# A change to a kernel

A Trainium2 kernel in Tile. Each change is traced through the code before it is run; then its result is given, and at the end why.

## The inputs

From the reference program:

~~~python
D_MODEL = 1024
BATCH = 1
SEQ = 256
DEPTH = 2
GRID_W = 64
CTX_LEN = 256
H_A = 4
DK_A = 128
DV_A = 128
CONV_K = 5
GDN_CHUNK = 64
HQ_B = 8
HKV_B = 2
GROUP_B = HQ_B // HKV_B
DH_B = 64
WINDOW = 128
WIN_BLOCK = 128
ROPE_BASE = 10000.0
H_C = 4
DK_C = 128
DV_C = 128
HGRN_CHUNK = 64
N_GROUPS = 4
EXPERTS_PER_GROUP = 8
N_EXPERTS = N_GROUPS * EXPERTS_PER_GROUP
TOP_K_IN_GROUP = 2
D_EXPERT = 512
MOE_BLOCK = 128
N_BRANCH = 3
DEEPNORM_ALPHA = (2 * DEPTH) ** 0.25
DEEPNORM_BETA = (8 * DEPTH) ** -0.25
LN_EPS = 1e-5
RMS_EPS = 1e-6
L2_EPS = 1e-6
MASK_VALUE = -1e30
F_FLOOR = 1e-30
A_QKV = 2 * H_A * DK_A + H_A * DV_A
IN_SIZES = (A_QKV, 2 * H_A, 2 * H_A, H_A * DV_A,
            HQ_B * DH_B, HKV_B * DH_B, HKV_B * DH_B,
            H_C * DK_C, 2 * H_C * DK_C, H_C * DV_C, H_C * DV_C,
            N_BRANCH * D_MODEL)
D_IN = sum(IN_SIZES)
IN_SPLIT_POINTS = tuple(int(v) for v in np.cumsum(IN_SIZES)[:-1])
F32 = jnp.float32
~~~

The reference program's inputs, by name, type and shape:

~~~text
x: float32 [1, 256, 1024]
c: float32 [1, 1024]
ctx: float32 [1, 256, 1024]
c_ctx: float32 [1024]
w_mod: float32 [2, 1024, 6144]
b_mod: float32 [2, 6144]
w_in: float32 [2, 1024, 8464]
conv_a: float32 [2, 5, 1536]
gdn_a_log: float32 [2, 2, 4]
gdn_dt_bias: float32 [2, 2, 4]
gdn_norm_w: float32 [2, 128]
attn_sink: float32 [2, 8]
hgrn_lb_logits: float32 [2, 2, 512]
hgrn_norm_w: float32 [2, 128]
w_branch_a: float32 [2, 512, 1024]
w_branch_b: float32 [2, 512, 1024]
w_branch_c: float32 [2, 512, 1024]
w_out: float32 [2, 1024, 1024]
ln1_g: float32 [2, 1024]
ln1_b: float32 [2, 1024]
ln2_g: float32 [2, 1024]
ln2_b: float32 [2, 1024]
w_group: float32 [2, 1024, 4]
b_group: float32 [2, 4]
w_router: float32 [2, 1024, 32]
b_router: float32 [2, 32]
w1: float32 [2, 32, 1024, 512]
w3: float32 [2, 32, 1024, 512]
w2: float32 [2, 32, 512, 1024]
~~~

## The kernel

This version passes the check below. Parts that the changes do not touch are left out, as marked.

~~~python
import math
from contextlib import ExitStack
import numpy as np
import concourse.bass as bass
import concourse.tile as tile
from concourse import mybir
from concourse.bass import ds
from concourse._compat import with_exitstack
F32 = mybir.dt.float32
F32R = mybir.dt.float32r
BF16 = mybir.dt.bfloat16
I32 = mybir.dt.int32
AF = mybir.ActivationFunctionType
OP = mybir.AluOpType
AX = mybir.AxisListType
PSUM = bass.MemoryType.PSUM
DRAM = bass.MemoryType.DRAM
P = 128
D = 1024
KD = D // P
T = 512
NB = T // P
CTX = 256
NLAYER = 2
NH = 4
HID = 512
NE = 32
NG = 4
# ... lines 29 to 36 left out
ALPHA = (2 * NLAYER) ** 0.25
LN_EPS, RMS_EPS, L2_EPS = 1e-5, 1e-6, 1e-6
ORDER = ((0, 1, 2, 3), (1, 0, 3, 2))
LEVELS = (64, 32, 16, 8, 4, 2, 1)
RB = 64
N_CST = 5
CST_NAMES = ("ident", "ui", "li", "us", "ls")
def shape_constants():
# ... lines 45 to 54 stand in the diff
    inv = (np.float32(10000.0) ** (-np.arange(quarter, dtype=np.float32) / np.float32(quarter))).astype(np.float32)
    ang_r = (t // 64).astype(np.float32)[None, :] * inv[:, None]
    ang_c = (t % 64).astype(np.float32)[None, :] * inv[:, None]
    cos = np.concatenate([np.cos(ang_r)] * 2 + [np.cos(ang_c)] * 2, 0)
    sin = np.concatenate([-np.sin(ang_r), np.sin(ang_r), -np.sin(ang_c), np.sin(ang_c)], 0)
# ... lines 60 to 65 left out
def backbone(ctx: ExitStack, tc: tile.TileContext, a, out, dbg=None, upto=None):
    nc = tc.nc
    dbg = dbg or {}
    def dump(name, src):
        if name in dbg:
            nc.sync.dma_start(dbg[name], src)
    const = ctx.enter_context(tc.tile_pool(name="const", bufs=1))
    wpool = ctx.enter_context(tc.tile_pool(name="wpool", bufs=4))
    dram = ctx.enter_context(tc.tile_pool(name="dscr", bufs=1, space=DRAM))
    psum = ctx.enter_context(tc.tile_pool(name="psum", bufs=1, space=PSUM))
# ... lines 76 to 81 stand in the diff
    ones = const.tile([P, P], F32, name="ones")
    nc.vector.memset(ones, 1.0)
    X = const.tile([P, NB, D], F32, name="X")
    def transpose(o, i):
        nc.tensor.transpose(o, i, ident[:i.shape[0], :i.shape[0]])
    def rsqrt(pool, y, x, n, tag):
        t = pool.tile([P, n], F32, name="rq_t", tag="sm", bufs=6)
        h = pool.tile([P, n], F32, name="rq_h", tag="sm", bufs=6)
        nc.vector.tensor_scalar(y.bitcast(I32), x.bitcast(I32), 1, None, op0=OP.arith_shift_right)
        nc.vector.tensor_scalar(y.bitcast(I32), y.bitcast(I32), -1.0, float(0x5f3759df), op0=OP.mult, op1=OP.add)
        nc.vector.tensor_scalar(h, x, -0.5, None, op0=OP.mult)
        for _ in range(3):
            nc.vector.tensor_mul(t, y, y)
            nc.vector.tensor_mul(t, t, h)
# ... lines 96 to 101 stand in the diff
        return wpool.tile([P, 1024], F32, tag="raw", name=name)
    def split_unit(kt, pieces):
        n = sum(cn for p in pieces for _, cn in p)
        hr, lr = [wtile(x)[:, :kt * n].bitcast(F32R).rearrange("p (k c) -> p k c", k=kt) for x in ("whi", "wlo")]
        off = 0
        for piece in pieces:
# ... lines 108 to 119 left out
    def cols_unit(src, c0, n, kt=KD):
        w = 1024 // kt
        return split_unit(kt, [[col_load(src, c, min(w, c0 + n - c))] for c in range(c0, c0 + n, w)])
    work = []
    state = {"unit": None}
    def enqueue(name, prepare, computes):
        u = {"name": name, "prepare": prepare, "w": None}
        for i, f in enumerate(computes):
            work.append((u, i == 0, f))
# ... lines 129 to 133 left out
        for _ in range(min(n, len(work))):
# ... lines 135 to 145 left out
    def mm3(ps, st, mv, kt):
        for k in range(kt):
            mm(ps, st[0](k), mv[0](k), start=(k == 0), stop=False)
            mm(ps, st[0](k), mv[1](k), start=False, stop=False)
            mm(ps, st[1](k), mv[0](k), start=False, stop=(k == kt - 1))
    modT = [const.tile([P, 6, 2, KD], F32, name=f"modT{i}") for i in range(NLAYER)]
# ... lines 152 to 159 stand in the diff
            th = pool.tile([16, P], F32, name="cth")
            nc.scalar.activation(th, r, AF.Tanh, scale=0.5)
            nc.vector.scalar_tensor_tensor(th, th, 1.0, r, op0=OP.add, op1=OP.mult)
            nc.vector.tensor_scalar(th, th, 0.5, None, op0=OP.mult)
# ... lines 164 to 167 left out
            for i in range(NLAYER):
                b = pool.tile([6 * KD, P], F32, name="bm", tag="bm")
                nc.sync.dma_start(b, a["b_mod"][i].rearrange("(v p) -> v p", p=P))
                ps = ps_tile([P, 512])
                transpose(ps[:, :6 * KD], b)
# ... lines 173 to 185 stand in the diff
            if k == KD - 1:
                finish()
        def finish():
            row = modp.tile([P, 256], F32, name="row", tag="row")
            nc.vector.tensor_copy(row, hold["ps"])
            if v in mod_d[l]:
                for j in range(4):
                    nc.scalar.dma_start(mod_d[l][v][:, j * 256:(j + 1) * 256], row[32 * j:32 * j + 2, :])
                return
            ps = ps_tile([P, 2, P])
            for x in range(2):
                transpose(ps[:, x], row[:, x * P:(x + 1) * P])
            for s in range(2):
                nc.vector.tensor_add(modT[l][:, v, s].rearrange("p (j x) -> p x j", x=2),
                                     ps.rearrange("p x (j m) -> p x j m", m=32)[:, :, :, s],
                                     bmT[l][:, v].rearrange("p (j x) -> p x j", x=2))
        return [lambda k=k: step(k) for k in range(KD)]
    modp = ctx.enter_context(tc.tile_pool(name="modrow", bufs=1))
    background = []
    def bg(n):
        for _ in range(min(n, len(background))):
            background.pop(0)()
# ... lines 208 to 216 left out
    def lower_bounds():
        with tc.tile_pool(name="lbp", bufs=1) as pool:
            lg = pool.tile([2, 3, HID], F32, name="lg")
            nc.sync.dma_start(lg[:, 0:2], a["hgrn_lb_logits"])
            nc.vector.tensor_max(lg[:, 2], lg[:, 0], lg[:, 1])
            for i in range(2):
                nc.vector.tensor_sub(lg[:, i], lg[:, i], lg[:, 2])
                nc.scalar.activation(lg[:, i], lg[:, i], AF.Exp)
            nc.vector.tensor_add(lg[:, 2], lg[:, 0], lg[:, 1])
            nc.vector.reciprocal(lg[:, 2], lg[:, 2])
# ... lines 227 to 238 stand in the diff
    mod_prepare()
    for v in (0, 1):
# ... lines 241 to 248 stand in the diff
        blocks = range(q0 // P, NB)
        nq = T - q0
        yD = [dram.tile([HID, T], F32, name=f"yD{l}_{i}") for i in range(3)]
        gD = dram.tile([HID, T], F32, name=f"gaD{l}")
# ... lines 253 to 257 left out
        mgD = dram.tile([3 * D, T], F32, name=f"mgD{l}")
        aD = [[dram.tile([P, NH * P], F32, name=f"aD{l}_{d}_{c}") for c in range(NB)] for d in range(2)]
        proj = ExitStack()
# ... lines 261 to 272 stand in the diff
            mm3(ps, (lambda k: hr[:, k, off:off + n], lambda k: lr[:, k, off:off + n]),
                (lambda k: hTr[:, 0, k, t0:], lambda k: hTr[:, 1, k, t0:]), KD)
        def proj_tok(unit, n, b, ps):
            hr, lr = unit
            tk = slice(b * P, (b + 1) * P)
            mm3(ps, (lambda k: hTr[:, 0, k, tk], lambda k: hTr[:, 1, k, tk]),
                (lambda k: hr[:, k, :n], lambda k: lr[:, k, :n]), KD)
        def bulk_T(name, col_units, dst, t0, silu=False):
            def compute(unit, off, r0):
                ps = ps_tile([P, T], "pj")
                proj_T(unit, off, P, t0, ps[:, t0:])
                st = stage.tile([P, T], F32, name="st", tag="st")
# ... lines 285 to 297 left out
        def bulk_tok(name, c0, n, dst):
            def compute(unit, u, bp):
                ps = ps_tile([P, 512], "pj")
                for b in range(2):
                    proj_tok(unit, 256, bp + b, ps[:, b * 256:(b + 1) * 256])
                st = stage.tile([P, 2, 256], F32, name="st", tag="st")
# ... lines 304 to 318 left out
        pa = A.enter_context(tc.tile_pool(name=f"A{l}", bufs=1))
# ... lines 320 to 341 left out
        ps = ps_tile([P, 512])
# ... lines 343 to 347 left out
            ps = ps_tile([P, T], "pj")
# ... lines 349 to 407 left out
            ps = ps_tile([P, T], "pj")
# ... lines 409 to 463 left out
        def chunk_decay(d, c):
# ... lines 465 to 469 left out
            E = tmp([P, NH, P])
# ... lines 471 to 473 left out
        for c in range(NB):
            with_q = c * P >= q0
            tk = slice(c * P, (c + 1) * P)
# ... lines 477 to 485 left out
            for d in range(2):
                E = E_next
# ... lines 488 to 493 left out
                if with_q:
                    at = tmp([P, NH, P])
                    for hp in range(2):
                        nc.vector.tensor_mul(at[:, 2 * hp:2 * hp + 2], kk[hp][:, :, 1], E[:, 2 * hp:2 * hp + 2])
                    nc.scalar.dma_start(aD[d][c].rearrange("p (h i) -> p h i", h=NH), at)
                fill()
        dump(f"kT{l}", kT)
# ... lines 501 to 507 stand in the diff
            nc.vector.tensor_copy(c1[Q[q], FW], Pm[Q[q], FW, Q[q]])
            nc.vector.transpose(c1[Q[q], BW], Pm[Q[q], BW, Q[q]])
        b1 = sv([P, 32, 32], "b1")
# ... lines 511 to 515 left out
        for r in range(30, -1, -1):
            n = 31 - r
            tv = tt[:, :n * n].rearrange("p (c m) -> p c m", m=n)
# ... lines 519 to 530 left out
        ps = ps_tile([P, 16, 32])
# ... lines 532 to 538 left out
        nc.scalar.activation(w32, ps, AF.Copy, scale=-1.0)
# ... lines 540 to 553 left out
        L_, R_ = slice(0, 32), slice(32, 64)
# ... lines 555 to 562 left out
        for lo, hi in ((0, 1), (2, 3)):
# ... lines 564 to 584 left out
        def finish_a(s):
            n8 = [P, 2, NH]
            bs = slice(2 * s, 2 * s + 2)
            tk = slice(s * CTX, (s + 1) * CTX)
# ... lines 589 to 594 left out
            t = pa.tile(n8, F32, name="on", tag="sm", bufs=6)
# ... lines 596 to 619 left out
        for st in range(NB):
# ... lines 621 to 625 left out
            if outp and st // 2 not in oaccs:
                oaccs[st // 2] = pa.tile([P, 2, NH, P], F32, name="oacc", tag="oacc", bufs=1)
            oc = lambda c: oaccs[c // 2][:, c % 2]
            R = [None, None]
# ... lines 630 to 698 left out
        B = ExitStack()
        pb = B.enter_context(tc.tile_pool(name=f"B{l}", bufs=1))
        qk = pb.tile([P, 5, T], F32, name="qk")
        nc.sync.dma_start(qk[:, 0:4, q0:], bD[0:HID, q0:].rearrange("(g p) t -> p g t", p=P))
        nc.sync.dma_start(qk[:, 4], bD[HID:HID + P])
        vT = pb.tile([P, T], F32, name="vT")
        nc.sync.dma_start(vT, bD[HID + P:HID + 2 * P])
        rope = pb.tile([P, 2, CTX], F32, name="rope")
# ... lines 707 to 712 stand in the diff
        ps = ps_tile([P, NB, P])
        for b in range(NB):
            transpose(ps[:, b], vT[:, b * P:(b + 1) * P])
        nc.vector.tensor_copy(vtok, ps)
        rot = pb.tile([P, 5, CTX], F32, name="rot")
# ... lines 718 to 724 left out
        def scores(qb, g):
# ... lines 726 to 732 left out
            mx, ngm, es, den = [sm[:, i] for i in range(4)]
# ... lines 734 to 761 left out
            yp = ps_tile([P, P], "pj")
# ... lines 763 to 786 left out
        C = ExitStack()
        pc = C.enter_context(tc.tile_pool(name=f"C{l}", bufs=1))
        lf = pc.tile([P, NB, 1024], F32, name="lf")
# ... lines 790 to 796 stand in the diff
        for c in range(NB):
            nc.sync.dma_start(lf[:, c], cfD[c * P:(c + 1) * P])
            nc.sync.dma_start(vC[:, c].rearrange("p h d -> p (h d)"), ciD[c * P:(c + 1) * P])
        def ct(shape, name, bufs=2):
            return pc.tile(shape, F32, name=name, tag=name, bufs=bufs)
# ... lines 802 to 817 left out
        b0 = blocks[0]
        nblk = len(blocks)
        heads = {}
        def head_begin(h):
            H = heads[h] = {}
# ... lines 823 to 850 left out
        def head_states(h):
            H = heads[h]
# ... lines 853 to 868 left out
        def level_decays(h, i):
            H = heads[h]
            E = H["E", i] = ct([P, 2, T], "E", 3)
            hb = (LEVELS + (0,))[i]
# ... lines 873 to 875 left out
            sh = [P, nq // (2 * hb), hb]
# ... lines 877 to 885 left out
        def level_products(h, i):
            H = heads[h]
            E = H["E", i]
            hb = (LEVELS + (0,))[i]
            right = H["qc"]
            if hb:
                right = E[:, 1]
                nc.gpsimd.tensor_mul(E[:, 1, q0:], E[:, 1, q0:], H["qc"][:, q0:])
# ... lines 894 to 912 stand in the diff
            for c in blocks:
                tk = slice(c * P, (c + 1) * P)
                adds = [(H["qd"][:, d, tk], H["Sc"][:, d, ORDER[d].index(c) - 1])
# ... lines 916 to 928 left out
        def head_store(h):
            H = heads.pop(h)
# ... lines 931 to 961 left out
                fill()
        C.close()
        if upto == "C":
# ... lines 965 to 986 stand in the diff
        mgr = pm.tile([P, 2, KD, nq], F32R, name="mg")
        Y_ = ExitStack()
        py = Y_.enter_context(tc.tile_pool(name=f"Y{l}", bufs=1, side="right"))
# ... lines 990 to 998 left out
        def branch_unit(br, u):
# ... lines 1000 to 1002 left out
            def load(dst):
                for half in range(2):
                    nc.sync.dma_start(dst[64 * half:64 * half + 64],
                                      w[256 * half:256 * half + 256, u * 256:(u + 1) * 256].rearrange(
                                          "(g p) c -> p g c", p=64))
            return split_unit(4, [[(load, 256)]])
        acc = {}
        def branch_compute(w, br, u, o):
# ... lines 1011 to 1014 left out
            ps = ps_tile([P, T], "pj")
# ... lines 1016 to 1020 left out
            dst = gt if br else acc[cg]
            nc.vector.scalar_tensor_tensor(dst, gt, 1.0, ps[:, :nq], op0=OP.add, op1=OP.mult)
            if br:
                nc.gpsimd.tensor_add(acc[cg], acc[cg], gt)
            if br == 2:
                nc.scalar.activation(mgr[:, 0, cg], acc[cg], AF.Copy)
                nc.vector.tensor_sub(mgr[:, 1, cg], acc[cg], mgr[:, 0, cg])
# ... lines 1028 to 1036 stand in the diff
        proj.close()
        dump(f"Y{l}", None)
        need("Y")
        Y_.close()
# ... lines 1041 to 1060 stand in the diff
            else:
# ... lines 1062 to 1067 stand in the diff
            for _ in range(n):
                load_piece(slots.pop(0))
        ew_tile = lambda: ew.tile([P, 2048], F32, name="we", tag="w")
        def out_compute(w, u, bp):
            hr, lr = w
            cs = slice(u * 256, (u + 1) * 256)
            ps = ps_tile([P, 2, 256], "pj")
            for i in range(2):
                tk = slice((bp + i) * P - q0, (bp + i + 1) * P - q0)
                mm3(ps[:, i], (lambda k: mgr[:, 0, k, tk], lambda k: mgr[:, 1, k, tk]),
                    (lambda k: hr[:, k], lambda k: lr[:, k]), KD)
            t = pz.tile([P, 2, 256], F32, name="ot", tag="ot", bufs=3)
            nc.vector.scalar_tensor_tensor(t, ps, 0.5, g1[bp // 2][:, cs][:, None, :].to_broadcast([P, 2, 256]),
# ... lines 1081 to 1094 stand in the diff
        if upto == f"M{l}":
# ... lines 1096 to 1105 stand in the diff
        wgt = pe.tile([P, 2, nb], F32, name="wgt")
        pos = pe.tile([P, 2, nb], F32, name="pos")
        posi = pe.tile([P, 2, nb], I32, name="posi")
        cnt_i = pe.tile([1, 2, NE], I32, name="cnt_i")
        R_ = ExitStack()
        pr = R_.enter_context(tc.tile_pool(name=f"R{l}", bufs=1, side="right"))
        wr = pr.tile([P, KD, NG + NE], F32, name="wr")
        nc.sync.dma_start(wr[:, :, 0:NG], a["w_group"][l].rearrange("(k p) c -> p k c", p=P))
        nc.sync.dma_start(wr[:, :, NG:], a["w_router"][l].rearrange("(k p) c -> p k c", p=P))
# ... lines 1115 to 1138 stand in the diff
            mx = pr.tile([P, nb], F32, name="mxi", tag="sm", bufs=8)
            nc.vector.tensor_reduce(m, vals, axis=AX.X, op=OP.max)
            nc.vector.tensor_tensor(eq, vals, m[:, :, None].to_broadcast(shp), OP.is_equal)
            nc.vector.tensor_mul(eq, eq, rk[:, None, :n].to_broadcast(shp))
            nc.vector.tensor_reduce(mx, eq, axis=AX.X, op=OP.max)
            nc.vector.tensor_tensor(oh, eq, mx[:, :, None].to_broadcast(shp), OP.is_equal)
        def sml(name):
            return pr.tile([P, nb], F32, name=name, tag="sm", bufs=8)
# ... lines 1147 to 1157 stand in the diff
        pen = pr.tile([P, nb, NG], F32, name="pen")
        nc.vector.tensor_scalar(pen, ohg, 1.0, 1e30, op0=OP.subtract, op1=OP.mult)
        nc.vector.tensor_mul(ml4, lg[:, :, NG:].rearrange("p b (g e) -> p b g e", g=NG),
                             ohg[:, :, :, None].to_broadcast(s4))
        nc.vector.tensor_add(ml4, ml4, pen[:, :, :, None].to_broadcast(s4))
        oh = [pr.tile([P, nb, NE], F32, name=f"oh{i}") for i in range(2)]
# ... lines 1164 to 1176 stand in the diff
        for b in range(nb):
            for bb in range(b):
                mm(prk[:, b], b16[:, 1], asg[:, bb], start=(bb == 0), stop=False)
            mm(prk[:, b], b16[:, 0], asg[:, b], start=(b == 0), stop=True)
# ... lines 1181 to 1191 left out
        nc.vector.tensor_copy(cnt_i, cs_[0:1])
        pall = pr.tile([P, nb, NE], F32, name="pall")
        nc.vector.tensor_add(pall, prk, cs_[:, 1][:, None, :].to_broadcast([P, nb, NE]))
        for i in range(2):
# ... lines 1196 to 1243 stand in the diff
                    for f in range(2):
                        mm(ph[f * RB:(f + 1) * RB, i], xt[:, k], w(k)[:, f * 256:(f + 1) * 256],
                           start=(k == 0), stop=(k == KD - 1))
            hd = px.tile([P, 256], F32, name="hd")
            nc.scalar.activation(hd, ph[:, 0], AF.Silu)
            nc.vector.tensor_mul(hd, hd, ph[:, 1])
            pt = ps_tile([P, 2, P])
            for j in range(2):
                transpose(pt[:, j], hd[:, j * P:(j + 1) * P])
            hh = px.tile([P, 2, P], F32, name="hh")
            nc.vector.tensor_copy(hh, pt)
            py = ps_tile([P, 512])
            for f in range(2):
                for j in range(2):
                    k = 2 * f + j
                    for dh in range(2):
                        mm(py[dh * RB:(dh + 1) * RB], hh[:, j, f * RB:(f + 1) * RB], w2(k)[:, dh * 512:(dh + 1) * 512],
                           start=(k == 0), stop=(k == 3))
            yo = px.tile([P, 512], F32, name="yo")
            nc.scalar.activation(yo, py, AF.Copy)
            for dh in range(2):
                st_ = nc.gpsimd.dma_start(ysD[ds(off, RB), dh * 512:(dh + 1) * 512], yo[dh * RB:(dh + 1) * RB])
# ... lines 1266 to 1307 stand in the diff
def kernel(**inputs):
    import concourse.bacc as bacc
    from concourse.bass_utils import run_bass_kernel_spmd
# ... lines 1311 to 1313 left out
    aps = {k.split("_", 1)[1]: nc.dram_tensor(k, v.shape, mybir.dt.from_np(v.dtype), kind="ExternalInput").ap()
           for k, v in arrays.items()}
# ... lines 1316 to 1320 left out
~~~

## The check

Each version is built for the chip and then run in the instruction-level simulator with its race detector on. The run must end, and the outputs must be finite and agree with the reference within bounds. A version can fail by a data race, a semaphore race, a deadlock, NaN or inf, wrong values, a read of memory that it has not written, or a refusal by the build. The simulator fills memory that was never written with NaN and refuses most reads of bytes that still belong to an earlier tile. Tile gives a tile its slot at its first write; tiles of one tag take their slots in the order in which the code first writes them, while other ready work may be reordered; a deadlock over slots is found when the kernel is built.

## Change 1, to the kernel above

~~~diff
--- before.py
+++ after.py
@@ -45,10 +45,8 @@
     p = np.arange(P)[:, None]
     f = np.arange(P)[None, :]
     cst = np.stack([p == f, p <= f, p >= f, p < f, p > f], 1).astype(np.float32)
-    lv = []
-    for hb in LEVELS[1:]:
-        lv.append((p // (2 * hb) == f // (2 * hb)) & (p // hb != f // hb))
-    lv.append(p == f)
+    p, f = p % 32, np.arange(32)[None, :]
+    lv = [(p // (2 * hb) == f // (2 * hb)) & (p // hb != f // hb) for hb in LEVELS[3:]] + [p == f]
     lvm = np.stack(lv, 1).astype(np.int32)
     t = np.arange(256)
     quarter = 16
@@ -76,6 +74,7 @@
     def ps_tile(shape, tag="mx", name="ps"):
         return psum.tile(shape, F32, tag=tag, name=name, bufs={"pj": 3, "mx": 4, "md": 1}[tag])
     mm = nc.tensor.matmul
+    Q = [slice(32 * q, 32 * q + 32) for q in range(4)]
     cst = const.tile([P, N_CST, P], F32, name="cst")
     nc.sync.dma_start(cst, a["cst"])
     ident, ui, li, us, ls = [cst[:, i] for i in range(N_CST)]
@@ -96,6 +95,10 @@
             nc.vector.scalar_tensor_tensor(y, t, 1.5, y, op0=OP.add, op1=OP.mult)
     def bcast_rows(dst, src_row):
         nc.sync.dma_start(dst, src_row.partition_broadcast(P))
+    def load_row(pool, name, src):
+        t = pool.tile([P, D], F32, name=name)
+        bcast_rows(t, src)
+        return t
     def wtile(name="w"):
         return wpool.tile([P, 2048], F32, tag="hl", name=name)
     def rtile(name="raw"):
@@ -152,8 +155,15 @@
     bmT = [const.tile([P, 6, KD], F32, name=f"bmT{i}") for i in range(NLAYER)]
     mod_d = [{v: dram.tile([2, D], F32, name=f"mod_d{i}_{v}") for v in (2, 5)} for i in range(NLAYER)]
     sT = const.tile([P, KD, 32], F32, name="sT")
+    lnT = const.tile([P, 4, NLAYER, KD], F32, name="lnT")
     def mod_prepare():
         with tc.tile_pool(name="modp", bufs=1) as pool:
+            r = pool.tile([4 * NLAYER * KD, P], F32, name="lnr")
+            for i, n in enumerate(("ln1_g", "ln1_b", "ln2_g", "ln2_b")):
+                nc.sync.dma_start(r[i * NLAYER * KD:(i + 1) * NLAYER * KD], a[n].rearrange("l (k p) -> (l k) p", p=P))
+            ps = ps_tile([P, 512])
+            transpose(ps[:, :4 * NLAYER * KD], r)
+            nc.vector.tensor_copy(lnT.rearrange("p n l k -> p (n l k)"), ps[:, :4 * NLAYER * KD])
             r = pool.tile([16, P], F32, name="cr")
             nc.sync.dma_start(r[0:8], a["c_ctx"].rearrange("(k p) -> k p", p=P))
             nc.sync.dma_start(r[8:16], a["c"].rearrange("b (k p) -> (b k) p", p=P))
@@ -173,13 +183,18 @@
                 nc.vector.tensor_copy(bmT[i].rearrange("p v k -> p (v k)"), ps[:, :6 * KD])
                 for v in (1, 4):
                     nc.vector.tensor_scalar(bmT[i][:, v], bmT[i][:, v], 1.0, None, op0=OP.add)
-    def mod_steps(l, v):
+    def mod_steps(l, v, ahead=0):
         hold = {}
+        def load(k):
+            if k < KD and k not in hold:
+                hold[k] = rtile("wmod")
+                nc.sync.dma_start(hold[k], a["w_mod"][l, k * P:(k + 1) * P, v * D:(v + 1) * D])
         def step(k):
             if k == 0:
                 hold["ps"] = ps_tile([P, 256], "md")
-            w = rtile("wmod")
-            nc.sync.dma_start(w, a["w_mod"][l, k * P:(k + 1) * P, v * D:(v + 1) * D])
+            for i in range(ahead + 1):
+                load(k + i)
+            w = hold[k]
             for j in range(4):
                 mm(hold["ps"][32 * j:32 * j + 32, :], sT[:, k, :], w[:, j * 256:(j + 1) * 256],
                    start=(k == 0), stop=(k == KD - 1))
@@ -227,12 +242,38 @@
             nc.vector.tensor_mul(lg[:, 0], lg[:, 1], lg[:, 2])
             nc.vector.tensor_scalar(lg[:, 1], lg[:, 0], -1.0, 1.0, op0=OP.mult, op1=OP.add)
             nc.scalar.dma_start(lbD.rearrange("x d h -> d x h"), lg[:, 0:2])
-    def modulated_T(dst, l, vsh, vsc, s, b0, nb, k):
+    def scale_shift(l, vsh, norm=None):
+        sc, sh = modT[l][:, vsh + 1], modT[l][:, vsh]
+        if norm is None:
+            return sc, sh
+        nl, i = norm
+        t = const.tile([P, 2, 2, KD], F32, name=f"ss{l}_{vsh}")
+        full = [P, 2, KD]
+        nc.gpsimd.tensor_mul(t[:, 0], sc, lnT[:, i, nl][:, None, :].to_broadcast(full))
+        nc.gpsimd.tensor_mul(t[:, 1], sc, lnT[:, i + 1, nl][:, None, :].to_broadcast(full))
+        nc.gpsimd.tensor_add(t[:, 1], t[:, 1], sh)
+        return t[:, 0], t[:, 1]
+    def x_T(b0, nb, k):
         ps = ps_tile([P, 512])
         for b in range(nb):
             transpose(ps[:, b * P:(b + 1) * P], X[:, b0 + b, k * P:(k + 1) * P])
-        nc.scalar.activation(dst, ps[:, :nb * P], AF.Identity, bias=modT[l][:, vsh, s, k:k + 1],
-                             scale=modT[l][:, vsc, s, k:k + 1])
+        return ps[:, :nb * P]
+    def normalise(pool, bs):
+        n = len(bs)
+        mv = pool.tile([P, n, 2], F32, name="bmv", tag="bmv", bufs=2)
+        ve, r = [pool.tile([P, n], F32, name="bve", tag="bve", bufs=4) for _ in range(2)]
+        for i, b in enumerate(bs):
+            st = pool.tile([P, 2, 6], F32, name="bst", tag="bst", bufs=2)
+            for j in range(2):
+                nc.vector.bn_stats(st[:, j], X[:, b, j * 512:(j + 1) * 512])
+            nc.vector.bn_aggr(mv[:, i], st)
+        nc.vector.tensor_scalar(ve, mv[:, :, 1], LN_EPS, None, op0=OP.add)
+        rsqrt(pool, r, ve, n, "l")
+        for i, b in enumerate(bs):
+            nc.vector.tensor_scalar(X[:, b], X[:, b], mv[:, i, 0:1], r[:, i:i + 1], op0=OP.subtract, op1=OP.mult)
+    def affine(eng, b, g_row, b_row):
+        eng.tensor_mul(X[:, b], X[:, b], g_row)
+        eng.tensor_add(X[:, b], X[:, b], b_row)
     for b in range(2):
         nc.sync.dma_start(X[:, b], a["ctx"][0, b * P:(b + 1) * P])
         nc.sync.dma_start(X[:, 2 + b], a["x"][0, b * P:(b + 1) * P])
@@ -241,8 +282,8 @@
         for f in mod_steps(0, v):
             f()
     lower_bounds()
-    for i, v in [(0, 2), (0, 3), (0, 4), (0, 5)] + [(1, v) for v in range(6)]:
-        background += mod_steps(i, v)
+    for v in range(2, 6):
+        background += mod_steps(0, v)
     for l in range(NLAYER):
         need_ctx = l < NLAYER - 1
         q0 = 0 if need_ctx else CTX
@@ -261,12 +302,15 @@
         hpool = proj.enter_context(tc.tile_pool(name=f"hT{l}", bufs=1))
         stage = proj.enter_context(tc.tile_pool(name=f"stage{l}", bufs=3))
         hTr = hpool.tile([P, 2, KD, T], F32R, name="hT")
+        ssc, ssh = scale_shift(l, 0, (l - 1, 2) if l else None)
         for s in range(2):
             for k in range(KD):
                 tk = slice(s * CTX, s * CTX + CTX)
+                ps = x_T(2 * s, 2, k)
                 ht = stage.tile([P, CTX], F32, name="ht", tag="st")
-                modulated_T(ht, l, 0, 1, s, 2 * s, 2, k)
-                nc.vector.tensor_copy(hTr[:, 0, k, tk], ht)
+                sc_, sh_ = ssc[:, s, k:k + 1], ssh[:, s, k:k + 1]
+                nc.scalar.activation(ht, ps, AF.Identity, bias=sh_, scale=sc_)
+                nc.scalar.activation(hTr[:, 0, k, tk], ps, AF.Identity, bias=sh_, scale=sc_)
                 nc.vector.tensor_sub(hTr[:, 1, k, tk], ht, hTr[:, 0, k, tk])
         def proj_T(unit, off, n, t0, ps):
             hr, lr = unit
@@ -501,7 +545,6 @@
         dump(f"Pm{l}", Pm)
         def sv(shape, name):
             return pa.tile(shape, F32, name=name, tag="sv", bufs=4)
-        Q = [slice(32 * q, 32 * q + 32) for q in range(4)]
         FW, BW = slice(0, 16), slice(16, 32)
         c1 = sv([P, 32, 32], "c1")
         for q in range(4):
@@ -707,6 +750,10 @@
         nc.sync.dma_start(rope, a["rope"])
         win = pb.tile([P, 2, CTX], F32, name="win")
         nc.sync.dma_start(win, a["win"])
+        if l:
+            lng, lnb = load_row(pb, "lng2", a["ln2_g"][l - 1]), load_row(pb, "lnb2", a["ln2_b"][l - 1])
+            for b in range(NB):
+                affine(nc.gpsimd, b, lng, lnb)
         sink = pb.tile([P, 8], F32, name="sink")
         bcast_rows(sink, a["attn_sink"][l])
         vtok = pb.tile([P, NB, P], F32, name="vtok")
@@ -790,7 +837,7 @@
         kf = pc.tile([P, NB, 1024], F32, name="kf")
         vC = pc.tile([P, NB, NH, P], F32, name="vC")
         nwC = pc.tile([P, 1], F32, name="nwC")
-        lvm = pc.tile([P, 7, P], I32, name="lvm")
+        lvm = pc.tile([P, 5, 32], I32, name="lvm")
         nc.sync.dma_start(lvm, a["lvm"])
         nc.sync.dma_start(nwC, a["hgrn_norm_w"][l].rearrange("(p o) -> p o", o=1))
         nc.vector.tensor_scalar(nwC, nwC, 0.5, None, op0=OP.mult)
@@ -894,19 +941,33 @@
                 EL = halves(E[:, 0], hb)
                 for s in range(2):
                     nc.vector.tensor_mul(EL[:, :, s], EL[:, :, s], halves(H["kt"][:, s], hb)[:, :, s])
-            ps = H["ps", i] = ps_tile([P, NB, P])
+            if i == 0:
+                ps = H["far"] = ps_tile([P, NB, P])
+                for c in blocks:
+                    tk = slice(c * P, (c + 1) * P)
+                    mm(ps[:, c], E[:, 0, tk], right[:, tk], start=True, stop=True)
+                return
+            if i > 1:
+                ps = H["near", i] = ps_tile([P, NB, 32])
             for c in blocks:
-                tk = slice(c * P, (c + 1) * P)
-                mm(ps[:, c], E[:, 0, tk], right[:, tk], start=True, stop=True)
+                for q in range(4):
+                    tk, tq = [slice(c * P + 32 * x, c * P + 32 * x + 32) for x in (q, q ^ 1 if i == 1 else q)]
+                    dst = H["far"][Q[q], c, Q[q ^ 1]] if i == 1 else ps[Q[q], c]
+                    mm(dst, E[:, 0, tk], right[:, tq], start=True, stop=True)
         def level_select(h, i):
             H = heads[h]
-            ps = H["ps", i]
-            if i == 0:
+            if i == 1:
                 H["at"] = ct([P, NB, P], "at")
-                nc.scalar.activation(H["at"][:, b0:], ps[:, b0:], AF.Copy)
-            else:
-                nc.vector.copy_predicated(H["at"][:, b0:], lvm[:, i - 1][:, None, :].to_broadcast([P, nblk, P]),
-                                          ps[:, b0:])
+                nc.scalar.activation(H["at"][:, b0:], H["far"][:, b0:], AF.Copy)
+            elif i == 2:
+                H["ad"] = ct([P, NB, 32], "ad")
+                nc.vector.tensor_copy(H["ad"][:, b0:], H["near", i][:, b0:])
+            elif i:
+                nc.vector.copy_predicated(H["ad"][:, b0:], lvm[:, i - 3][:, None, :].to_broadcast([P, nblk, 32]),
+                                          H["near", i][:, b0:])
+            if i == len(LEVELS):
+                for q in range(4):
+                    nc.gpsimd.tensor_copy(H["at"][Q[q], b0:, Q[q]], H["ad"][Q[q], b0:])
         def head_out(h):
             H = heads[h]
             po = H["po"] = ps_tile([P, NB, P])
@@ -965,22 +1026,6 @@
             dump(f"yC{l}", yD[2])
             proj.close()
             return
-        def load_row(pool, name, src):
-            t = pool.tile([P, D], F32, name=name)
-            bcast_rows(t, src)
-            return t
-        def layer_norm(pool, b, g_row, b_row):
-            st = pool.tile([P, 2, 6], F32, name="bst", tag="bst", bufs=2)
-            mv = pool.tile([P, 4], F32, name="bmv", tag="bmv", bufs=2)
-            xb = X[:, b]
-            for i in range(2):
-                nc.vector.bn_stats(st[:, i], xb[:, i * 512:(i + 1) * 512])
-            nc.vector.bn_aggr(mv[:, 0:2], st)
-            nc.vector.tensor_scalar(mv[:, 2:3], mv[:, 1:2], LN_EPS, None, op0=OP.add)
-            rsqrt(pool, mv[:, 3:4], mv[:, 2:3], 1, "l")
-            nc.vector.tensor_scalar(xb, xb, mv[:, 0:1], mv[:, 3:4], op0=OP.subtract, op1=OP.mult)
-            nc.vector.tensor_mul(xb, xb, g_row)
-            nc.vector.tensor_add(xb, xb, b_row)
         streams = (0, 1) if need_ctx else (1,)
         M = ExitStack()
         pm = M.enter_context(tc.tile_pool(name=f"M{l}", bufs=1, side="right"))
@@ -1028,9 +1073,13 @@
         for u, br in [(0, 0), (0, 1), (1, 0), (1, 1), (0, 2), (1, 2), (2, 0), (2, 1), (2, 2), (3, 0), (3, 1), (3, 2)]:
             enqueue("Y", lambda br=br, u=u: branch_unit(br, u),
                     [lambda w, br=br, u=u, o=o: branch_compute(w, br, u, o) for o in range(2)])
-        for u in range(4):
-            enqueue("O", lambda u=u: cols_unit(a["w_out"][l], u * 256, 256),
-                    [lambda w, u=u, bp=bp: out_compute(w, u, bp) for bp in range(q0 // P, NB, 2)])
+        bps = range(q0 // P, NB, 2)
+        for us_ in ((0,), (1,), (2, 3)):
+            o_units = {u: {"name": "O", "prepare": lambda u=u: cols_unit(a["w_out"][l], u * 256, 256), "w": None}
+                       for u in us_}
+            for bp in bps:
+                for u in us_:
+                    work.append((o_units[u], bp == bps[0], lambda w, u=u, bp=bp: out_compute(w, u, bp)))
         dump(f"M{l}", None)
         need("M")
         bg(len(background))
@@ -1041,20 +1090,13 @@
         Z_ = ExitStack()
         pz = Z_.enter_context(tc.tile_pool(name=f"Z{l}", bufs=1, side="right"))
         g1 = mod_rows(pz, l, 2, streams)
-        lng, lnb = load_row(pz, "lng", a["ln1_g"][l]), load_row(pz, "lnb", a["ln1_b"][l])
         W_ = ExitStack()
         NEW = 6
         ew = W_.enter_context(tc.tile_pool(name=f"ew{l}", bufs=NEW))
         pieces = {}
         queue = [0]
         slots = []
-        def load_piece(pool_tile):
-            i = queue[0]
-            e, j = divmod(i, 6)
-            if e >= NE:
-                return
-            queue[0] += 1
-            t = pool_tile()
+        def fetch(e, j, t):
             if j < 4:
                 src = a["w1" if j < 2 else "w3"][l, e, (j % 2) * 512:(j % 2 + 1) * 512, :]
                 tv = t.rearrange("p (k c) -> p k c", k=4)
@@ -1062,6 +1104,14 @@
                 src = a["w2"][l, e, (j % 2) * 256:(j % 2 + 1) * 256, :]
                 tv = t.rearrange("p (k c) -> p k c", k=2)
             nc.sync.dma_start(tv, src.rearrange("(k p) c -> p k c", p=P))
+            return tv
+        def load_piece(pool_tile):
+            i = queue[0]
+            e, j = divmod(i, 6)
+            if e >= NE:
+                return
+            queue[0] += 1
+            tv = fetch(e, j, pool_tile())
             pieces[i] = tv
             slots.append(pool_tile)
         def reload(n):
@@ -1081,14 +1131,22 @@
                                            op0=OP.mult, op1=OP.mult)
             nc.vector.scalar_tensor_tensor(X[:, bp:bp + 2, cs], X[:, bp:bp + 2, cs], ALPHA, t,
                                            op0=OP.mult, op1=OP.add)
+            if queue[0] < NEW:
+                load_piece(ew_tile)
+            if u == 3:
+                normalise(pz, [bp, bp + 1])
         dump(f"O{l}", None)
         need("O")
-        for _ in range(NEW):
+        while queue[0] < NEW:
             load_piece(ew_tile)
-        for _ in range(4):
-            load_piece(lambda: wtile("we"))
-        for b in blocks:
-            layer_norm(pz, b, lng, lnb)
+        lnrow = wtile("lnrow").rearrange("p (x d) -> p x d", x=2)
+        bcast_rows(lnrow[:, 0], a["ln1_g"][l])
+        bcast_rows(lnrow[:, 1], a["ln1_b"][l])
+        we_tile = lambda: wtile("we")
+        for _ in range(3):
+            load_piece(we_tile)
+        if need_ctx:
+            background.extend(mod_steps(l + 1, 0, 2) + mod_steps(l + 1, 1, 2))
         Z_.close()
         M.close()
         dump(f"x1_{l}", X)
@@ -1096,10 +1154,12 @@
             W_.close()
             return
         dump(f"R{l}", None)
+        QT = 256
         nt = nq
         nb = nt // P
         b0 = q0 // P
         ns = 2 * nt
+        nqt = ns // QT
         E_ = ExitStack()
         pe = E_.enter_context(tc.tile_pool(name=f"E{l}", bufs=1, side="right"))
         XS = pe.tile([P, KD, ns + RB], F32, name="XS")
@@ -1115,24 +1175,36 @@
         br_ = pr.tile([P, NG + NE], F32, name="br_")
         bcast_rows(br_[:, 0:NG], a["b_group"][l])
         bcast_rows(br_[:, NG:], a["b_router"][l])
-        io = pr.tile([P, ns], F32, name="io")
-        nc.gpsimd.iota(io, pattern=[[1, ns]], base=0, channel_multiplier=0, allow_small_or_imprecise_dtypes=True)
+        io = pr.tile([P, QT], F32, name="io")
+        nc.gpsimd.iota(io, pattern=[[1, QT]], base=0, channel_multiplier=0, allow_small_or_imprecise_dtypes=True)
+        qoff = pr.tile([P, nqt], F32, name="qoff")
+        nc.gpsimd.iota(qoff, pattern=[[QT, nqt]], base=0, channel_multiplier=0, allow_small_or_imprecise_dtypes=True)
         rk = pr.tile([P, NE], F32, name="rk")
-        nc.vector.tensor_scalar(rk, io[:, :NE], -1.0, 100.0, op0=OP.mult, op1=OP.add)
+        nc.gpsimd.tensor_scalar(rk, io[:, :NE], -1.0, 100.0, op0=OP.mult, op1=OP.add)
         b16 = pr.tile([P, 2, P], BF16, name="b16")
-        nc.vector.tensor_copy(b16[:, 0], us)
-        nc.vector.memset(b16[:, 1], 1.0)
-        h2T = pr.tile([P, KD, nt], F32, name="h2T")
+        nc.gpsimd.tensor_copy(b16[:, 0], us)
+        nc.gpsimd.memset(b16[:, 1], 1.0)
+        nc.gpsimd.memset(XS[:, :, ns:], 0.0)
+        ssc, ssh = scale_shift(l, 3, (l, 0))
+        def half_tile(dt, name):
+            return pr.tile([P, nt], dt, name=name, tag="h", bufs=2 * KD)
+        h2T = [half_tile(F32, "h2T") for _ in range(KD)]
+        lg = pr.tile([P, nb, NG + NE], F32, name="lg")
         for s in streams:
             for k in range(KD):
                 tk = slice(s * CTX - q0, s * CTX - q0 + CTX)
-                modulated_T(h2T[:, k, tk], l, 3, 4, s, 2 * s, 2, k)
-        lgp = ps_tile([P, nb, NG + NE])
-        for b in range(nb):
-            for k in range(KD):
-                mm(lgp[:, b], h2T[:, k, b * P:(b + 1) * P], wr[:, k], start=(k == 0), stop=(k == KD - 1))
-        lg = pr.tile([P, nb, NG + NE], F32, name="lg")
-        nc.vector.tensor_add(lg, lgp, br_[:, None, :].to_broadcast([P, nb, NG + NE]))
+                nc.scalar.activation(h2T[k][:, tk], x_T(2 * s, 2, k), AF.Identity, bias=ssh[:, s, k:k + 1],
+                                     scale=ssc[:, s, k:k + 1])
+            lgp = ps_tile([P, 2, NG + NE])
+            for i in range(2):
+                b = 2 * s - b0 + i
+                for k in range(KD):
+                    mm(lgp[:, i], h2T[k][:, b * P:(b + 1) * P], wr[:, k], start=(k == 0), stop=(k == KD - 1))
+            nc.vector.tensor_add(lg[:, 2 * s - b0:2 * s - b0 + 2], lgp,
+                                 br_[:, None, :].to_broadcast([P, 2, NG + NE]))
+            bg(4)
+        for b in blocks:
+            affine(nc.gpsimd, b, lnrow[:, 0], lnrow[:, 1])
         def first_max(vals, n, oh, m):
             shp = [P, nb, n]
             eq = pr.tile(shp, F32, name="eq", tag="eq", bufs=2)
@@ -1147,11 +1219,6 @@
         ohg = pr.tile([P, nb, NG], F32, name="ohg")
         gm, gw, m1, m2 = [pr.tile([P, nb], F32, name=n) for n in ("gm", "gw", "m1", "m2")]
         first_max(lg[:, :, 0:NG], NG, ohg, gm)
-        eg = pr.tile([P, nb, NG], F32, name="eg")
-        nc.vector.tensor_sub(eg, lg[:, :, 0:NG], gm[:, :, None].to_broadcast([P, nb, NG]))
-        nc.scalar.activation(eg, eg, AF.Exp)
-        nc.vector.tensor_reduce(gw, eg, axis=AX.X, op=OP.add)
-        nc.vector.reciprocal(gw, gw)
         s4 = [P, nb, NG, EPG]
         ml = pr.tile([P, nb, NE], F32, name="ml")
         ml4 = ml.rearrange("p b (g e) -> p b g e", g=NG)
@@ -1164,13 +1231,6 @@
         first_max(ml, NE, oh[0], m1)
         nc.vector.scalar_tensor_tensor(ml, oh[0], -3e30, ml, op0=OP.mult, op1=OP.add)
         first_max(ml, NE, oh[1], m2)
-        e2, den = sml("e2"), sml("den")
-        nc.vector.tensor_sub(e2, m2, m1)
-        nc.scalar.activation(e2, e2, AF.Exp)
-        nc.vector.tensor_scalar(den, e2, 1.0, None, op0=OP.add)
-        nc.vector.reciprocal(den, den)
-        nc.vector.tensor_mul(wgt[:, 0], gw, den)
-        nc.vector.tensor_mul(wgt[:, 1], wgt[:, 0], e2)
         asg = pr.tile([P, nb, NE], BF16, name="asg")
         nc.vector.tensor_add(asg, oh[0], oh[1])
         prk = ps_tile([P, nb, NE])
@@ -1196,48 +1256,64 @@
             nc.vector.tensor_mul(oh[i], oh[i], pall)
             nc.vector.tensor_reduce(pos[:, i], oh[i], axis=AX.X, op=OP.add)
         nc.vector.tensor_copy(posi, pos)
-        nc.vector.memset(XS[:, :, ns:], 0.0)
-        on = pr.tile([P, nb, ns], F32R, name="on")
-        for b in range(nb):
-            o1 = pr.tile([P, ns], F32, name="o1", tag="o1", bufs=1)
-            nc.vector.tensor_scalar(o1, io, pos[:, 0, b:b + 1], None, op0=OP.is_equal)
-            nc.vector.scalar_tensor_tensor(on[:, b], io, pos[:, 1, b:b + 1], o1, op0=OP.is_equal, op1=OP.add)
-        for k in range(KD):
+        bg(4)
+        posq = pr.tile([P, 2, nb, nqt], F32, name="posq")
+        nc.vector.tensor_sub(posq, pos[:, :, :, None].to_broadcast([P, 2, nb, nqt]),
+                             qoff[:, None, None, :].to_broadcast([P, 2, nb, nqt]))
+        h2r = []
+        def token_major(k):
             ps = ps_tile([P, nb, P])
             for b in range(nb):
-                transpose(ps[:, b], h2T[:, k, b * P:(b + 1) * P])
-            h2r = pr.tile([P, 2, nb, P], F32R, name="h2r", tag="h2r", bufs=2)
-            nc.scalar.activation(h2r[:, 0], ps, AF.Copy)
-            nc.vector.tensor_sub(h2r[:, 1], ps, h2r[:, 0])
-            for hf in range(ns // 512):
-                sl = slice(hf * 512, (hf + 1) * 512)
-                ps = ps_tile([P, 512], "pj")
-                for b in range(nb):
-                    for x in range(2):
-                        mm(ps, h2r[:, x, b], on[:, b, sl], start=(b == 0 and x == 0), stop=(b == nb - 1 and x == 1))
-                if hf:
-                    nc.vector.tensor_copy(XS[:, k, sl], ps)
+                transpose(ps[:, b], h2T[k][:, b * P:(b + 1) * P])
+            hi, lo = [half_tile(F32R, x).rearrange("p (b c) -> p b c", b=nb) for x in ("h2hi", "h2lo")]
+            nc.scalar.activation(hi, ps, AF.Copy)
+            nc.vector.tensor_sub(lo, ps, hi)
+            h2r.append((hi, lo))
+        def permute(q):
+            on = pr.tile([P, nb, QT], F32R, name="on", tag="on", bufs=2)
+            for b in range(nb):
+                o1 = pr.tile([P, QT], F32, name="o1", tag="o1", bufs=2)
+                nc.vector.tensor_scalar(o1, io, posq[:, 0, b, q:q + 1], None, op0=OP.is_equal)
+                nc.vector.scalar_tensor_tensor(on[:, b], io, posq[:, 1, b, q:q + 1], o1, op0=OP.is_equal, op1=OP.add)
+            for kp in range(0, KD, 2):
+                ps = ps_tile([P, 2, QT], "pj")
+                for i in range(2):
+                    if len(h2r) <= kp + i:
+                        token_major(kp + i)
+                    for b in range(nb):
+                        for x in range(2):
+                            mm(ps[:, i], h2r[kp + i][x][:, b], on[:, b], start=(b == 0 and x == 0),
+                               stop=(b == nb - 1 and x == 1))
+                sl = slice(q * QT, (q + 1) * QT)
+                if kp % 4:
+                    nc.vector.tensor_copy(XS[:, kp:kp + 2, sl], ps)
                 else:
-                    nc.scalar.activation(XS[:, k, sl], ps, AF.Copy)
-        dump(f"pos{l}", pos.rearrange("p a b -> p (a b)"))
-        dump(f"XS{l}", XS)
-        R_.close()
-        NE2 = 3
-        ew2 = E_.enter_context(tc.tile_pool(name=f"ew2{l}", bufs=NE2, side="right"))
-        px = E_.enter_context(tc.tile_pool(name=f"px{l}", bufs=2, side="right"))
+                    nc.scalar.activation(XS[:, kp:kp + 2, sl], ps, AF.Copy)
+        permute(0)
+        eg = pr.tile([P, nb, NG], F32, name="eg")
+        nc.vector.tensor_sub(eg, lg[:, :, 0:NG], gm[:, :, None].to_broadcast([P, nb, NG]))
+        nc.scalar.activation(eg, eg, AF.Exp)
+        nc.vector.tensor_reduce(gw, eg, axis=AX.X, op=OP.add)
+        nc.vector.reciprocal(gw, gw)
+        e2, den = sml("e2"), sml("den")
+        nc.vector.tensor_sub(e2, m2, m1)
+        nc.scalar.activation(e2, e2, AF.Exp)
+        nc.vector.tensor_scalar(den, e2, 1.0, None, op0=OP.add)
+        nc.vector.reciprocal(den, den)
+        nc.vector.tensor_mul(wgt[:, 0], gw, den)
+        nc.vector.tensor_mul(wgt[:, 1], wgt[:, 0], e2)
+        WHY = "a slot is counted once, so start and count stay within the slots"
         ysD = dram.tile([ns + RB, D], F32, name=f"ysD{l}")
-        zr = px.tile([RB, D], F32, name="zr", bufs=1)
-        nc.gpsimd.memset(zr, 0.0)
-        nc.scalar.dma_start(ysD[ns:ns + RB], zr)
-        for _ in range(NE2):
-            load_piece(lambda: ew2.tile([P, 2048], F32, name="we", tag="w"))
-        WHY = "a slot is counted once, so start and count stay within the slots"
-        def expert_block(e, off):
-            w1 = lambda k: pieces[6 * e + k // 4][:, k % 4]
-            w3 = lambda k: pieces[6 * e + 2 + k // 4][:, k % 4]
-            w2 = lambda k: pieces[6 * e + 4 + k // 2][:, k % 2]
-            xt = px.tile([P, KD, RB], F32, name="xt")
-            nc.vector.tensor_copy(xt, XS[:, :, ds(off, RB)])
+        def expert_block(px, e, off, piece=None):
+            piece = piece or (lambda j: pieces[6 * e + j])
+            w1 = lambda k: piece(k // 4)[:, k % 4]
+            w3 = lambda k: piece(2 + k // 4)[:, k % 4]
+            w2 = lambda k: piece(4 + k // 2)[:, k % 2]
+            if isinstance(off, int):
+                xt = XS[:, :, off:off + RB]
+            else:
+                xt = px.tile([P, KD, RB], F32, name="xt")
+                nc.vector.tensor_copy(xt, XS[:, :, ds(off, RB)])
             ph = ps_tile([P, 2, 256])
             for i, w in enumerate((w1, w3)):
                 for k in range(KD):
@@ -1266,42 +1342,86 @@
                 if dh:
                     tc.declare_no_dep(st_.ins, prev.ins, reason="the other columns")
                 prev = st_
-        for e in range(NE):
-            cnt = nc.values_load(cnt_i[0:1, 0, e:e + 1], min_val=0, max_val=nt, skip_runtime_bounds_check_because=WHY)
-            off = nc.values_load(cnt_i[0:1, 1, e:e + 1], min_val=0, max_val=ns, skip_runtime_bounds_check_because=WHY)
-            more = lambda i: nc.s_assert_within(off + i, 0, ns, skip_runtime_bounds_check_because=WHY)
+        def counted(i, e, top):
+            return nc.values_load(cnt_i[0:1, i, e:e + 1], min_val=0, max_val=top, skip_runtime_bounds_check_because=WHY)
+        def more(i):
+            return nc.s_assert_within(i, 0, ns, skip_runtime_bounds_check_because=WHY)
+        cnt = counted(0, 0, nt)
+        with tc.tile_pool(name=f"px0{l}", bufs=1, side="right") as px0:
+            with ExitStack() as deeper:
+                for off in range(RB, QT, RB):
+                    deeper.enter_context(tc.If(cnt > off))
+                    expert_block(px0, 0, off)
+            expert_block(px0, 0, 0)
+        reload(6)
+        bg(4)
+        for q in range(1, nqt):
+            permute(q)
+        bg(len(background))
+        dump(f"XS{l}", XS)
+        R_.close()
+        NE2 = 3
+        ew2 = E_.enter_context(tc.tile_pool(name=f"ew2{l}", bufs=NE2, side="right"))
+        px = E_.enter_context(tc.tile_pool(name=f"px{l}", bufs=2, side="right"))
+        zr = px.tile([RB, D], F32, name="zr", bufs=1)
+        nc.gpsimd.memset(zr, 0.0)
+        nc.scalar.dma_start(ysD[ns:ns + RB], zr)
+        def streamed(e):
+            last = [None, None]
+            def piece(j):
+                if last[0] != j:
+                    last[:] = [j, we_tile()]
+                    last[1] = fetch(e, j, last[1])
+                return last[1]
+            return piece
+        cnt = counted(0, 0, nt)
+        with tc.If(cnt > QT):
+            with tc.For_i(QT, cnt, RB) as i:
+                expert_block(px, 0, more(i), streamed(0))
+        load_piece(we_tile)
+        for _ in range(NE2):
+            load_piece(lambda: ew2.tile([P, 2048], F32, name="we", tag="w"))
+        for e in range(1, NE):
+            cnt, off = counted(0, e, nt), counted(1, e, ns)
             with tc.If(cnt > RB):
-                expert_block(e, more(RB))
+                expert_block(px, e, more(off + RB))
                 with tc.If(cnt > 2 * RB):
                     with tc.For_i(2 * RB, cnt, RB) as i:
-                        expert_block(e, more(i))
-            expert_block(e, off)
+                        expert_block(px, e, more(off + i))
+            expert_block(px, e, off)
             reload(6)
         W_.close()
         dump(f"F{l}", None)
         F_ = ExitStack()
         pf = F_.enter_context(tc.tile_pool(name=f"F{l}", bufs=1))
         g2 = mod_rows(pf, l, 5, streams)
-        lng, lnb = load_row(pf, "lng2", a["ln2_g"][l]), load_row(pf, "lnb2", a["ln2_b"][l])
+        yg = {}
         for b in range(nb):
-            yg = []
             for i in range(2):
-                t = pf.tile([P, D], F32, name="yg", tag="yg", bufs=4)
+                t = yg[b, i] = pf.tile([P, D], F32, name="yg", tag="yg", bufs=2 * nb)
                 nc.gpsimd.indirect_dma_start(out=t, out_offset=None, in_=ysD,
                                              in_offset=bass.IndirectOffsetOnAxis(ap=posi[:, i, b:b + 1], axis=0))
-                yg.append(t)
-            nc.vector.tensor_scalar(yg[0], yg[0], wgt[:, 0, b:b + 1], None, op0=OP.mult)
-            nc.vector.scalar_tensor_tensor(yg[0], yg[1], wgt[:, 1, b:b + 1], yg[0], op0=OP.mult, op1=OP.add)
-            nc.vector.tensor_mul(yg[0], yg[0], g2[(b0 + b) // 2])
-            nc.vector.scalar_tensor_tensor(X[:, b0 + b], X[:, b0 + b], ALPHA, yg[0], op0=OP.mult, op1=OP.add)
-            layer_norm(pf, b0 + b, lng, lnb)
-            if l == NLAYER - 1:
+        for b in range(nb):
+            y0, y1 = yg[b, 0], yg[b, 1]
+            nc.scalar.activation(y0, y0, AF.Copy, scale=wgt[:, 0, b:b + 1])
+            nc.vector.scalar_tensor_tensor(y0, y1, wgt[:, 1, b:b + 1], y0, op0=OP.mult, op1=OP.add)
+            nc.vector.tensor_mul(y0, y0, g2[(b0 + b) // 2])
+            nc.vector.scalar_tensor_tensor(X[:, b0 + b], X[:, b0 + b], ALPHA, y0, op0=OP.mult, op1=OP.add)
+            if b % 2:
+                normalise(pf, [b0 + b - 1, b0 + b])
+        if l == NLAYER - 1:
+            lng, lnb = load_row(pf, "lng2", a["ln2_g"][l]), load_row(pf, "lnb2", a["ln2_b"][l])
+            for b in range(nb):
+                affine(nc.vector, b0 + b, lng, lnb)
                 nc.sync.dma_start(out[0, b * P:(b + 1) * P], X[:, b0 + b])
         F_.close()
         E_.close()
         dump(f"x2_{l}", X)
         if upto == f"E{l}":
             return
+        if need_ctx:
+            for v in range(2, 6):
+                background += mod_steps(l + 1, v)
 INPUTS = ["x", "c", "ctx", "c_ctx", "w_mod", "b_mod", "w_in", "conv_a", "gdn_a_log", "gdn_dt_bias", "gdn_norm_w",
           "attn_sink", "hgrn_lb_logits", "hgrn_norm_w", "w_branch_a", "w_branch_b", "w_branch_c", "w_out",
           "ln1_g", "ln1_b", "ln2_g", "ln2_b", "w_group", "b_group", "w_router", "b_router", "w1", "w3", "w2"]
~~~

### Trace

1. Hunks in order.
- `shape_constants`: `lvm` becomes [128,5,32].
- `Q` moves up; `load_row` moves up.
- `lnT` is added: [P,4,2,8], filled through a 64-row transpose.
- `mod_steps` gains `ahead` loads, tag "raw" (4 slots).
- `modulated_T` becomes `scale_shift` plus `x_T`; `normalise` and `affine` split the layer norm.
- `hTr` high part now comes from ScalarE.
- B applies layer 0's second affine on GpSimd.
- C: `far`/`near` PSUM tiles and the `ad` tile.
- O work is reordered, with weight loads and `normalise` inside `out_compute`.
- `lnrow` sits in tag "hl"; three "we" pieces instead of four.
- Router: tag "h" (16 slots), permutation in quarters of 256.
- Expert 0 runs early, in pool `px0`; overflow weights are streamed.
- F: 2*nb gather tiles, ScalarE scaling, delayed affine.

2. Masks. LEVELS is 64,32,16,8,4,2,1, so i runs 0..7 and i=7 is the diagonal. `LEVELS[3:]` gives 8,4,2,1, plus `p == f`: five masks. The index `i - 3` gives 0 at i=3 (hb=8) and 4 at i=7. Level 2 (hb=16) is copied whole and later levels replace smaller blocks. Counts agree. Lines 60 to 65, which might use the rebound `p` and `f`, are left out.

3. `far`. Level 0 writes a 128x128 product per block. Level 1 writes `H["far"][Q[q], c, Q[q ^ 1]]` with keys from q and queries from q^1. For q=0 that is partitions 0-31, columns 32-63; for q=3, partitions 96-127, columns 64-95. Does `start=True` damage neighbours? It clears bits, not data, as the Trainium skill's PSUM page states, and each product is a single matmul with no accumulation to follow, so old columns stay. The diagonal 32-blocks hold level 0 junk in `at` until the `gpsimd.tensor_copy(H["at"][Q[q], b0:, Q[q]], ...)` at i=7. All 16 sub-blocks thus get the right level.

4. Can `far` starve "mx"? Level 1 allocates nothing, so `far` spans two levels in place of two tiles. `near` is 4*32*4 = 512 bytes, one bank. The scheduling loop is left out, but the count does not grow. GpSimd reads only SBUF here (`ad`), and `copy_predicated` has only one data operand in PSUM.

5. `lnT`. Rows i*16..i*16+15 of `r` are four DMAs covering all 64 rows; the transpose writes 64 columns, read as (n l k). `lnT[:, i, nl]` is [P,8], broadcast to [P,2,8]. With the normalised x, modulation is x*g*sc + b*sc + sh; the code has t0 = sc*g and t1 = sc*b + sh. `bmT` already holds +1 for v=1,4. Correct.

6. Is modT ready in time? Layer 0: v=0,1 are run up front, and v=2..5 by `bg(len(background))` before the Z pool. Layer 1: v=0,1 are appended at the end of O: 16 steps, taken by two `bg(4)` in the stream loop, one after `posi`, one after expert 0, then `bg(len(background))`. Layer 1's first `scale_shift` comes later. v=2..5 are appended at the end of layer 0 and drained before Z of layer 1. After that, in layer 1, `bg` finds an empty list.

7. `ahead=2`. Step 0 loads 0,1,2; step 3 ends with 5 loaded; step 7 loads none new. At most three tiles live in four "raw" slots, and the O units have finished with theirs. "md" has one slot, and v=1's first matmul follows v=0's `finish` copy.

8. O order. (0,), (1,), then (2,3) per bp. For layer 0, u=3 at bp=0 follows u=0,1,2 at bp=0, so `normalise(pz, [bp, bp + 1])` sees every column. Units 2 and 3 need two "hl" tiles each: four slots, exactly the pool. No later unit is queued after 3, so a look-ahead has nothing to claim. The loop that handles the flag (lines 129 to 145) is left out. Layer 1 makes four computes, and `while queue[0] < NEW` supplies the other two loads.

9. Deferred affine. `x_T` reads X before `affine(nc.gpsimd, b, lnrow...)` in program order; the residual add in F comes after. Layer 0's second affine waits until B of layer 1, after hTr is built and before O reads X. The last layer applies it before the output DMA. No path adds an unscaled X.

10. Tag "h": 8 + 16 tiles in 16 slots; can it block? After transpose k, there are 7-k h2T tiles left and 2(k+1) new ones: 8+k+1. At k=3 that is 4+8=12; at k=7 it is 0+16. Before `hi` of k=7 there are 14 new and one h2T, or none once the transpose has read it. The transposes precede the writes, so slots free without a cycle. The router matmuls were earlier readers.

11. Permutation. `posq` = pos - q*256, compared with io 0..255; nqt is 4, then 2. Per bank, group i=0 stops before group i=1 starts. The "pj" tile is 2*256*4 = 2048 bytes. `permute(0)` fills columns 0-255 for all eight k; later calls reuse `h2r`.

12. Early expert 0. Its static blocks 64, 128, 192, 0 read columns up to 255, all written by `permute(0)`. Rows beyond cnt spill into the next expert's rows, and experts 1.. rewrite these later. `cnt > QT` goes through the streamed loop before expert 1. `zr` fills ysD[ns:] before any block able to reach that tail. Layer 1 has cnt at most 256, so its streamed branch is built but never taken.

13. Pieces. Pieces 0-5 are in ew, 6-8 in "hl". `reload(6)` loads 9-14, then 15 goes to "hl" and 16-18 to ew2. Expert 1's reload pops 6..11 in order. Does the stream have a slot? `lnrow` plus 6,7,8 fill "hl"; `lnrow` is freed after the GpSimd affine, and the streamed tiles rotate through its slot one at a time (j = 0,1,2,3,4,5), each last read before the next is fetched. Piece 15 takes it afterwards.

14. Space. Old `on`, h2T, o1, io, h2r: 16+16+4+4+8 = 48 KiB. New: 32 for "h", 8 for `on`, 2 for o1, 1 for io: 43 KiB, plus about 4 KiB in px0. F gains 8 KiB in layer 0 with ew's 48 KiB released. B gains 8 KiB; its total cannot be formed.

15. `activation(y0, y0, AF.Copy, scale=wgt[...])` uses a [P,1] pointer scale, an operand form the Trainium skill's ScalarE page gives for ACTIVATE. Gathers read ysD after its tracked writes, and 8 tiles cover 8 gathers.

16. No certain fault was found. The riskiest access is expert 0's early read of XS, closed by `permute(0)` covering all k for columns 0-255; next is the streamed "hl" rotation, closed by the release of `lnrow`. Remaining doubt lies in left-out lines and space in B. The forecast is a pass.

Verdict before the run: it passes the check (chance of passing: 75 in 100).

### Result

The version deadlocked.

~~~text
DeadlockException: Deadlock detected!
Tile we_8830 (needed by I-8831, InstDMACopy from kernel.py::1106) is waiting for a slot of tag 'w' of pool 'ew0' (bufs=6); all of that tag's slots are held by we_8228, we_8230, we_8232, we_8234, we_8236, we_8238.
Tile we_8555 (needed by I-8539, BassTileConditionalBlock from kernel.py::1378) is waiting for a slot of tag 'hl' of pool 'wpool' (bufs=4); only 3 of that tag's slots are held (by we_7514, we_7516, we_7518), but this control-flow block can't start until as many are free as its body uses.
Tile we_9040 (needed by I-9041, InstDMACopy from kernel.py::1106) is waiting for a slot of tag 'w' of pool 'ew20' (bufs=3); all of that tag's slots are held by we_8622, we_8624, we_8626.
Tile wmod_15397 (needed by I-15398, InstDMACopy from kernel.py::191) is waiting for a slot of tag 'raw' of pool 'wpool' (bufs=4); all of that tag's slots are held by raw_15340, raw_15344, raw_15350, raw_15354.
If the tiles on a line above must be live at the same time, raise bufs= for their tag or give some of them another tag.
  line 1437, in kernel: with tile.TileContext(nc) as tc:
~~~

## Trying a fix

The 'hl' line is the root. `streamed(0)` takes its weight tiles, we_8555 the first, through `we_tile` inside `with tc.If(cnt > QT)`. That block is scheduled as one unit and must find all the slots its body uses free at its start. Three of four are held by we_7514, we_7516 and we_7518, pieces 6, 7 and 8, which expert 1 reads only after the block, so one free slot is not enough. The 'ew0' and 'ew20' lines show later pieces waiting behind the stopped experts; the 'raw' line is likely the same, through layer 1's weight units. The change set this off with `last[:] = [j, we_tile()]`. A repair needs slots without a holder across the block: `ew2` is open there, and its own pieces are loaded only afterwards.

~~~diff
--- before.py
+++ after.py
@@ -1371,5 +1371,5 @@
             def piece(j):
                 if last[0] != j:
-                    last[:] = [j, we_tile()]
+                    last[:] = [j, ew2.tile([P, 2048], F32, name="we", tag="w")]
                     last[1] = fetch(e, j, last[1])
                 return last[1]
~~~

Tiles of tag 'w' in `ew2` are first written in code order, so pieces 16 to 18 follow the block and all three slots are free at its start. Six streamed tiles rotate through three slots, each last read before the next but one is needed. Piece 15 takes the slot of `lnrow`. No space is added. The risk is how a loop body reserves six tiles of a three-slot tag, and a race, space or value fault that the deadlock hid. Chance of passing: 77 in 100.

The patched version passed the check.

The run confirms that the streamed tiles were the block: six of them in the body build with the three slots of `ew2`. It does not test the reading of the 'raw' line, which rests on left-out lines, and the patched version was not run on a chip. The patch cures the fault. It gives up an overlap: the 'ew20' line shows that pieces 16 to 18 could be written ahead of the block, and now they follow it. No other printed `tc.If` body takes weight tiles.

## Why change 1 failed

The rule that decides the case comes from the message: for a tag of which its body uses no tile written before the block, a control-flow block starts only when as many slots are free as its body uses, up to that tag's `bufs`. Rotation inside the body does not reduce that to one slot when each new piece takes a tile of its own. Expert 1's readers of pieces 6, 7 and 8 use `px` tiles of the tags that the block's body writes first, and tiles of one tag take their slots in code order, so these readers stay behind the block and no wait could free the slots of the pieces first.

Before the change, `expert_block` took its weights from `pieces` alone, and `load_piece` and `reload` filled those outside any block, so no body claimed a weight slot.

On a chip. The build stops while the instructions are being ordered, so no program exists and nothing reaches a chip.

The trace in hindsight. Step 13 reached the place and closed it wrongly: "the streamed tiles rotate through its slot one at a time (j = 0,1,2,3,4,5), each last read before the next is fetched." It treated six tiles in a conditional body like straight-line code, where a slot may pass from tile to tile. It did not check how a block claims slots. Its own inventory, `lnrow` plus pieces 6, 7 and 8 in four slots, already gave the decisive number: one free slot when the block starts.

Tile schedules everything inside an `If` as a discrete unit, which should have raised the question. Step 16 then named this rotation as its second risk and closed it with the release of `lnrow`, which frees one slot only. The patched version keeps the six tiles and their rotation, but in a tag where no slot is held across the block. The piece numbering in step 13 and the space sums in step 14 recount correctly.

To carry over. When a change allocates tiles inside a `tc.If` or `tc.For_i` body, count, for each tag of which the body uses no tile written before the block, the tiles that the body uses, up to that tag's `bufs`, against the slots free when the block starts; the slot of a tile written before the block and last read after it is not free. Six tiles that could rotate through one free slot of four in straight-line code do not satisfy that count.
